# Finer pairwise hand-over of the transposed normalised activations, hi-first projection passes, and reordered work on the scalar and tensor engines

A Trainium2 kernel in raw Bass, reviewed for correctness before it was run.

## The reference

~~~python
import jax, jax.numpy as jnp
from jax import lax
import numpy as np
D_MODEL = 1024
BATCH = 1
SEQ = 256
DEPTH = 2
HEAD_DIM = 64
A_HEADS = 8
A_KV_RANK = 128
IDX_HEADS = 4
IDX_DIM = 64
IDX_TOPK_MAX = 256
B_HEADS = 8
C_HEADS = 16
MOBA_BLOCK = 256
MOBA_TOPK = 3
Q_BLOCK = 128
D_FF = -(-8 * D_MODEL // (3 * 256)) * 256
DEEPNORM_ALPHA = (2 * DEPTH) ** 0.25
DEEPNORM_BETA = (8 * DEPTH) ** -0.25
EVEN_IN = A_HEADS * HEAD_DIM + A_KV_RANK + IDX_HEADS * IDX_DIM + IDX_DIM + IDX_HEADS + 3 * B_HEADS * HEAD_DIM
ODD_IN = 3 * C_HEADS * HEAD_DIM
NEG = -1e30
kernel_name = "hybrid_dsa_stickbreak_moba_deepnorm"
def layer_norm(x, g, b, eps=1e-5):
    xf = x.astype(jnp.float32)
    mu = xf.mean(-1, keepdims=True)
    var = jnp.square(xf - mu).mean(-1, keepdims=True)
    return ((xf - mu) * lax.rsqrt(var + eps) * g.astype(jnp.float32) + b.astype(jnp.float32)).astype(x.dtype)
def rms_norm(x, g, eps=1e-6):
    xf = x.astype(jnp.float32)
    return (xf * lax.rsqrt(jnp.mean(xf * xf, -1, keepdims=True) + eps) * g.astype(jnp.float32)).astype(x.dtype)
def alibi_slopes(n):
    return jnp.asarray(2.0 ** (-8.0 * np.arange(1, n + 1) / n), dtype=jnp.float32)
def to_qblocks(t):
    B, S = t.shape[:2]
    return t.reshape((B, S // Q_BLOCK, Q_BLOCK) + t.shape[2:]).swapaxes(0, 1)
def from_qblocks(t):
    t = t.swapaxes(0, 1)
    return t.reshape((t.shape[0], t.shape[1] * t.shape[2]) + t.shape[3:])
def dsa_attention(q, c_kv, q_idx, k_idx, w_idx, w_uk, w_uv):
    B, S = q.shape[:2]
    topk = min(IDX_TOPK_MAX, S // 4)
    nq = S // Q_BLOCK
    slopes = alibi_slopes(A_HEADS)
    key_pos = jnp.arange(S)
    q_lat = jnp.einsum('bshd,hdr->bshr', q, w_uk)
    def block(args):
        qb, qib, wb, t0 = args
        tq = t0 + jnp.arange(Q_BLOCK)
        causal = key_pos[None, :] <= tq[:, None]
        dots = jnp.einsum('bqhd,bsd->bqhs', qib, k_idx).astype(jnp.float32) * IDX_DIM ** -0.5
        index = jnp.einsum('bqh,bqhs->bqs', wb.astype(jnp.float32), jax.nn.relu(dots))
        index = jnp.where(causal[None], index, NEG)
        _, sel = lax.top_k(index, topk)
        c_sel = jax.vmap(lambda c, i: c[i])(c_kv, sel)
        valid = sel <= tq[None, :, None]
        dist = (tq[None, :, None] - sel).astype(jnp.float32)
        logits = jnp.einsum('bqhr,bqkr->bqhk', qb, c_sel).astype(jnp.float32) * HEAD_DIM ** -0.5
        logits = logits - slopes[None, None, :, None] * dist[:, :, None, :]
        logits = jnp.where(valid[:, :, None, :], logits, NEG)
        p = jax.nn.softmax(logits, axis=-1).astype(c_sel.dtype)
        o_lat = jnp.einsum('bqhk,bqkr->bqhr', p, c_sel)
        return jnp.einsum('bqhr,hrd->bqhd', o_lat, w_uv)
    out = lax.map(block, (to_qblocks(q_lat), to_qblocks(q_idx), to_qblocks(w_idx),
                          jnp.arange(nq, dtype=jnp.int32) * Q_BLOCK))
    return from_qblocks(out)
def stick_breaking_attention(q, k, v):
    B, S = q.shape[:2]
    nq = S // Q_BLOCK
    key_pos = jnp.arange(S)
    def block(args):
        qb, t0 = args
        tq = t0 + jnp.arange(Q_BLOCK)
        strict = (key_pos[None, :] < tq[:, None])[None, None]
        z = jnp.einsum('bqhd,bshd->bhqs', qb, k).astype(jnp.float32) * HEAD_DIM ** -0.5
        log_beta = jax.nn.log_sigmoid(z)
        log_1m = jnp.where(strict, jax.nn.log_sigmoid(-z), 0.0)
        log_rem = lax.cumsum(log_1m, axis=3, reverse=True) - log_1m
        a = jnp.where(strict, jnp.exp(log_beta + log_rem), 0.0)
        return jnp.einsum('bhqs,bshd->bqhd', a.astype(v.dtype), v)
    out = lax.map(block, (to_qblocks(q), jnp.arange(nq, dtype=jnp.int32) * Q_BLOCK))
    return from_qblocks(out)
def moba_attention(q, k, v):
    B, S, H, D = q.shape
    P = MOBA_BLOCK
    nb = -(-S // P)
    kk = min(MOBA_TOPK, nb)
    pad = nb * P - S
    kp = jnp.pad(k, ((0, 0), (0, pad), (0, 0), (0, 0)))
    vp = jnp.pad(v, ((0, 0), (0, pad), (0, 0), (0, 0)))
    k_blk = kp.reshape(B, nb, P, H, D).transpose(0, 3, 1, 2, 4)
    v_blk = vp.reshape(B, nb, P, H, D).transpose(0, 3, 1, 2, 4)
    k_mean = k_blk.astype(jnp.float32).mean(axis=3)
    slopes = alibi_slopes(H)
    nq = S // Q_BLOCK
    q_chunks = q.reshape(B * nq, Q_BLOCK, H, D)
    b_ids = jnp.repeat(jnp.arange(B, dtype=jnp.int32), nq)
    t0s = jnp.tile(jnp.arange(nq, dtype=jnp.int32) * Q_BLOCK, B)
    hidx = jnp.arange(H)[None, :, None]
    blk_off = jnp.arange(P)
    def block(args):
        qb, b, t0 = args
        kb, vb, km = k_blk[b], v_blk[b], k_mean[b]
        tq = t0 + jnp.arange(Q_BLOCK)
        cur = t0 // P
        gate = jnp.einsum('qhd,hnd->qhn', qb.astype(jnp.float32), km)
        gate = jnp.where((jnp.arange(nb) < cur)[None, None, :], gate, NEG)
        _, sel = lax.top_k(gate, kk)
        k_sel = kb[hidx, sel]
        v_sel = vb[hidx, sel]
        k_own = lax.dynamic_index_in_dim(kb, cur, axis=1, keepdims=False)
        v_own = lax.dynamic_index_in_dim(vb, cur, axis=1, keepdims=False)
        scale = HEAD_DIM ** -0.5
        s_sel = jnp.einsum('qhd,qhrpd->qhrp', qb, k_sel).astype(jnp.float32) * scale
        s_own = jnp.einsum('qhd,hpd->qhp', qb, k_own).astype(jnp.float32) * scale
        pos_sel = sel[..., None] * P + blk_off
        pos_own = cur * P + blk_off
        s_sel = s_sel - slopes[None, :, None, None] * (tq[:, None, None, None] - pos_sel).astype(jnp.float32)
        s_own = s_own - slopes[None, :, None] * (tq[:, None, None] - pos_own[None, None, :]).astype(jnp.float32)
        s_sel = jnp.where((sel < cur)[..., None], s_sel, NEG)
        s_own = jnp.where((pos_own[None, :] <= tq[:, None])[:, None, :], s_own, NEG)
        logits = jnp.concatenate([s_sel.reshape(Q_BLOCK, H, kk * P), s_own], axis=-1)
        p = jax.nn.softmax(logits, axis=-1).astype(v.dtype)
        p_sel = p[..., :kk * P].reshape(Q_BLOCK, H, kk, P)
        p_own = p[..., kk * P:]
        return (jnp.einsum('qhrp,qhrpd->qhd', p_sel, v_sel)
                + jnp.einsum('qhp,hpd->qhd', p_own, v_own))
    out = lax.map(block, (q_chunks, b_ids, t0s))
    return out.reshape(B, S, H, D)
def dsa_stick_mixer(x, w_in, kv_norm, w_uk, w_uv, w_out):
    B, S, _ = x.shape
    widths = (A_HEADS * HEAD_DIM, A_KV_RANK, IDX_HEADS * IDX_DIM, IDX_DIM, IDX_HEADS,
              B_HEADS * HEAD_DIM, B_HEADS * HEAD_DIM, B_HEADS * HEAD_DIM)
    cuts = np.cumsum(widths)[:-1].tolist()
    q_a, c_kv, q_idx, k_idx, w_idx, q_b, k_b, v_b = jnp.split(x @ w_in, cuts, axis=-1)
    o_a = dsa_attention(q_a.reshape(B, S, A_HEADS, HEAD_DIM), rms_norm(c_kv, kv_norm),
                        q_idx.reshape(B, S, IDX_HEADS, IDX_DIM), k_idx,
                        w_idx * IDX_HEADS ** -0.5, w_uk, w_uv)
    o_b = stick_breaking_attention(q_b.reshape(B, S, B_HEADS, HEAD_DIM),
                                   k_b.reshape(B, S, B_HEADS, HEAD_DIM),
                                   v_b.reshape(B, S, B_HEADS, HEAD_DIM))
    o = jnp.concatenate([o_a.reshape(B, S, -1), o_b.reshape(B, S, -1)], axis=-1)
    return o @ w_out
def moba_mixer(x, w_in, w_out):
    B, S, _ = x.shape
    q, k, v = jnp.split(x @ w_in, 3, axis=-1)
    shp = (B, S, C_HEADS, HEAD_DIM)
    o = moba_attention(q.reshape(shp), k.reshape(shp), v.reshape(shp))
    return o.reshape(B, S, -1) @ w_out
def swiglu(x, w_gate, w_up, w_down):
    return (jax.nn.silu(x @ w_gate) * (x @ w_up)) @ w_down
def setup_inputs(seed: int = 0) -> dict:
    key = jax.random.key(seed)
    ks = jax.random.split(key, 16)
    n_even = (DEPTH + 1) // 2
    n_odd = DEPTH // 2
    f32 = jnp.float32
    nrm = lambda k, shp, s: jax.random.normal(k, shp, f32) * s
    return {
        "x": jax.random.normal(ks[0], (BATCH, SEQ, D_MODEL), f32),
        "even_w_in": nrm(ks[1], (n_even, D_MODEL, EVEN_IN), D_MODEL ** -0.5),
        "even_kv_norm": 1.0 + nrm(ks[2], (n_even, A_KV_RANK), 0.05),
        "even_w_uk": nrm(ks[3], (n_even, A_HEADS, HEAD_DIM, A_KV_RANK), A_KV_RANK ** -0.5),
        "even_w_uv": nrm(ks[4], (n_even, A_HEADS, A_KV_RANK, HEAD_DIM), A_KV_RANK ** -0.5),
        "even_w_out": nrm(ks[5], (n_even, D_MODEL, D_MODEL), D_MODEL ** -0.5 * DEEPNORM_BETA),
        "odd_w_in": nrm(ks[6], (n_odd, D_MODEL, ODD_IN), D_MODEL ** -0.5),
        "odd_w_out": nrm(ks[7], (n_odd, D_MODEL, D_MODEL), D_MODEL ** -0.5 * DEEPNORM_BETA),
        "ln_mix_g": 1.0 + nrm(ks[8], (DEPTH, D_MODEL), 0.05),
        "ln_mix_b": nrm(ks[9], (DEPTH, D_MODEL), 0.02),
        "ffn_gate": nrm(ks[10], (DEPTH, D_MODEL, D_FF), D_MODEL ** -0.5),
        "ffn_up": nrm(ks[11], (DEPTH, D_MODEL, D_FF), D_MODEL ** -0.5),
        "ffn_down": nrm(ks[12], (DEPTH, D_FF, D_MODEL), D_FF ** -0.5 * DEEPNORM_BETA),
        "ln_ffn_g": 1.0 + nrm(ks[13], (DEPTH, D_MODEL), 0.05),
        "ln_ffn_b": nrm(ks[14], (DEPTH, D_MODEL), 0.02),
    }
def reference(x, even_w_in, even_kv_norm, even_w_uk, even_w_uv, even_w_out, odd_w_in, odd_w_out,
              ln_mix_g, ln_mix_b, ffn_gate, ffn_up, ffn_down, ln_ffn_g, ln_ffn_b):
    h = x
    for i in range(DEPTH):
        j = i // 2
        if i % 2 == 0:
            m = dsa_stick_mixer(h, even_w_in[j], even_kv_norm[j], even_w_uk[j], even_w_uv[j], even_w_out[j])
        else:
            m = moba_mixer(h, odd_w_in[j], odd_w_out[j])
        h = layer_norm(DEEPNORM_ALPHA * h + m, ln_mix_g[i], ln_mix_b[i])
        f = swiglu(h, ffn_gate[i], ffn_up[i], ffn_down[i])
        h = layer_norm(DEEPNORM_ALPHA * h + f, ln_ffn_g[i], ln_ffn_b[i])
    return h
_drawn_inputs = setup_inputs
def setup_inputs(seed=0):
    import zlib
    import numpy as np
    out = dict(_drawn_inputs(seed))
    spreads = {}
    factors = {'even_kv_norm': 8.0}
    for name, (base, spread) in spreads.items():
        noise = np.random.default_rng([zlib.crc32(name.encode()), seed]).standard_normal(out[name].shape)
        drawn = base * np.exp(spread * noise) if base else spread * noise
        out[name] = __import__('jax').numpy.asarray(drawn.astype(out[name].dtype))
    for name, factor in factors.items():
        out[name] = (out[name] * factor).astype(out[name].dtype)
    return out
~~~

## The kernel before

This version passed the check below.

Parts that the change does not touch are left out, as marked.

~~~python
from contextlib import ExitStack
import concourse.bass as bass
from concourse import mybir
F32 = mybir.dt.float32
F32R = mybir.dt.float32r
ALU = mybir.AluOpType
ACT = mybir.ActivationFunctionType
AX_X = mybir.AxisListType.X
P = 128
D = 1024
S = 256
KT = D // P
DH = 64
A_HEADS, B_HEADS, C_HEADS, I_HEADS = 8, 8, 16, 4
GH = 4
TOPK = min(256, S // 4)
DFF = -(-8 * D // (3 * 256)) * 256
FT = DFF // P
PAIRS = FT // 2
ALPHA = (2 * 2) ** 0.25
LN_EPS, RMS_EPS = 1e-5, 1e-6
CW = 2048
HW = CW // 2
RING, RAW = 6, 2
AHEAD = 4
# ... lines 26 to 29 left out
CHUNKS = L1_FFN + 3 * PAIRS
NORM_CHUNK = (L0_OUT + 3, L1_IN - 1, L1_OUT + 3, CHUNKS - 1)
NEG = -1e30
MASKED = -1e38
TAKEN = -3e38
TRI = 3 * P
def build(nc, x, xT, stream, w_uk, w_uv, kv_norm, ln_rows, consts, out):
    with ExitStack() as ctx:
        def sb(name, shape, dt=F32):
            return ctx.enter_context(nc.sbuf_tensor(name, shape, dt))
        def sem(name):
            return ctx.enter_context(nc.semaphore(name))
# ... lines 42 to 66 left out
        bank = [ctx.enter_context(nc.psum_tensor(f"bank{b}", [P, 512], F32)) for b in range(8)]
# ... lines 68 to 118 left out
        acc_done, res_done, stat_done, mv_ready, lnv_ready, rstd_ready, norm_ready = (
            sem("acc_done"), sem("res_done"), sem("stat_done"), sem("mv_ready"), sem("lnv_ready"),
            sem("rstd_ready"), sem("norm_ready"))
        tr0_done, tr1_done, scaled = sem("tr0_done"), sem("tr1_done"), sem("scaled")
        gate_done, silu_ready, amul_ready, ahi_ready, alo_ready = (
            sem("gate_done"), sem("silu_ready"), sem("amul_ready"), sem("ahi_ready"), sem("alo_ready"))
        stored = sem("stored")
        block = ctx.enter_context(nc.Block())
        A_UNITS, B_UNITS = A_HEADS + 4, B_HEADS + 2
        A_FILL = {u: (4 + j // 2, j % 2) for j, u in enumerate((0, 1, 2, 3, 4, 5, 6, 8))}
        B_FILL = {m: (8 + m // 2, m % 2) for m in range(B_UNITS)}
        C_START = (0, 1, 2, 4, 5, 7, 8, 10, 11, 13, 14, 16, 17, 18, 19, 20)
        C_AT = {u: hd for hd, u in enumerate(C_START)}
        C_UNITS = 26
        C_FILL = {u: (3 + j // 2, j % 2) for j, u in enumerate([*range(22), 24, 25])}
        C_NORM = {C_START[GH * g + GH - 1] + 3: g for g in range(4)}
        C_TURN = {u + 2: g for u, g in C_NORM.items()}
        LOOPS = (PAIRS - 3) // 2
        FF_SLOT = [t % 4 for t in range(FT - 2)] + [4, 5]
        TR_BANK = (4, 0, 4)
        def turned_groups(G):
            return G + 1 if G < 2 else G - 1
        def tr_bank(n, t, a):
            return bank[TR_BANK[n] + 2 * t + a][:].rearrange("p (k s) -> p k s", k=4)
        def rows_bank(t):
            return bank[2 * t][:].rearrange("p (t f) -> p t f", t=2)
        @block.sync
        def _(sp):
            half = (slice(0, HW), slice(HW, CW))
            sp.dma_start(raw[:, 0, half[0]], stream[0][:, half[0]]).then_inc(raw_loaded[0][0], 16)
            for j in range(2):
                sp.dma_start(hT[:, 4 * j:4 * j + 4], xT[:, 4 * j:4 * j + 4]).then_inc(xT_loaded[j], 16)
            sp.dma_start(raw[:, 0, half[1]], stream[0][:, half[1]]).then_inc(raw_loaded[0][1], 16)
            for j in range(2):
                sp.dma_start(raw[:, 1, half[j]], stream[1][:, half[j]]).then_inc(raw_loaded[1][j], 16)
            with sp.Fori(1, CHUNKS // RAW) as i:
                for s in range(RAW):
                    for j in range(2):
                        sp.wait_ge(wlo_ready, 2 * RAW * i + (2 * (s - RAW) + j + 1))
                        sp.dma_start(raw[:, s, half[j]], stream[RAW * i + s][:, half[j]]
                                     ).then_inc(raw_loaded[s][j], 16)
            for t in range(2):
                for a in range(2):
                    cols = slice(a * 512, (a + 1) * 512)
                    sp.wait_ge(norm_ready, 12 + 2 * t + a + 1)
                    sp.dma_start(out[t][:, cols], h[:, t, cols]).then_inc(stored, 16)
            sp.wait_ge(stored, 64)
        @block.gpsimd
        def _(pool):
# ... lines 168 to 177 left out
            nc.gpsimd.affine_select(out=diag, in_=diag, pattern=[[0, 2], [-1, P]], compare_op=ALU.is_ge, fill=NEG,
                                    base=0, channel_multiplier=1).then_inc(idx_masked, 1)
            pool.dma_start(h[:], x).then_inc(x_loaded, 16)
            def zero_future(t, done, n, ready):
                blocks = t.rearrange("p (b c) -> p b c", b=3)[:, 0:3:2, :]
                pool.wait_ge(done, n)
                nc.gpsimd.affine_select(out=blocks, in_=blocks, pattern=[[0, 2], [1, P]], compare_op=ALU.is_gt,
                                        fill=0.0, base=0, channel_multiplier=-1).then_inc(ready, 1)
            for m in range(B_UNITS):
                if m < B_HEADS:
# ... lines 188 to 190 left out
            for n in range(4):
                if n % 2 == 0:
                    pool.wait_ge(z_done if n == 0 else scores_done, B_HEADS if n == 0 else A_HEADS + C_HEADS)
                else:
                    pool.wait_ge(norm_ready, 4 * n)
                pool.dma_start(grow, ln_rows[n, 0].partition_broadcast(P)).then_inc(rows_loaded, 16)
                pool.dma_start(brow, ln_rows[n, 1].partition_broadcast(P)).then_inc(rows_loaded, 16)
                if n < 3:
                    for b in range(4):
                        part = (slice(None), slice(2 * b, 2 * b + 2), slice(0, P))
                        pool.wait_ge(hThi0_ready, 4 * n + b + 1)
                        nc.gpsimd.tensor_tensor(hTlo[part], hT[part], hThi[part].bitcast(F32), ALU.subtract
                                                ).then_inc(hTlo0_ready, 1)
        @block.scalar
        def _(act):
            def split_hi_half(c, j, i=0):
                act.wait_ge(raw_loaded[c % RAW][j], 16 * (c // RAW + 1) + 16 * (RING // RAW) * i)
                nc.scalar.copy(whi[:, c % RING, j * HW:(j + 1) * HW], raw[:, c % RAW, j * HW:(j + 1) * HW]
                               ).then_inc(whi_ready, 1)
            def split_hi(c, i=0):
                if c >= RING or not isinstance(i, int):
                    act.wait_ge(chunk_used, c - RING + 1 + RING * i)
                for j in range(2):
                    split_hi_half(c, j, i)
            def evac_proj(c, n, dst, scale=1.0):
                act.wait_ge(chunk_used, c + 1)
                nc.scalar.activation(dst, bank[4 + n % 2][:].rearrange("p (t c) -> p t c", t=2), ACT.Copy,
                                     scale=scale).then_inc(proj_evac, 1)
            def exp_rows(n, hd):
# ... lines 220 to 226 left out
                nc.scalar.activation(p[:, P:TRI], p[:, P:TRI], ACT.Exp, bias=nmax[:, n % 3, 1:2],
                                     accum_out=rsum[:, g % 2, 1, hd % GH:hd % GH + 1]).then_inc(probs_ready, 1)
            def evac_probT(n):
                act.wait_ge(probT_done, n + 1)
                if n >= 2:
                    act.wait_ge(pv_done, n - 1)
                nc.scalar.copy(probT[:, n % 2], bank[1][:, 0:TRI]).then_inc(probT_ready, 1)
            def evac_oT_hi(G, kt):
                if G in (2, 3):
                    act.wait_ge(pv_done, A_HEADS + GH * (G - 1))
                else:
                    act.wait_ge(otr_done, turned_groups(G))
                nc.scalar.copy(oThi[:, kt:kt + 2, :], bank[2 + G % 2][:].rearrange("p (k s) -> p k s", k=2)
                               ).then_inc(oThi_ready, 1)
            def norm_rstd(n, t):
                k = 2 * n + t
                act.wait_ge(mv_ready, k + 1)
                nc.scalar.activation(lnv[:, t:t + 1], mv[:, t, 1:2], ACT.Ln, bias=eps[:, 0:1]).then_inc(lnv_ready, 1)
                act.wait_ge(lnv_ready, k + 1)
                nc.scalar.activation(rstd[:, t:t + 1], lnv[:, t:t + 1], ACT.Exp, scale=-0.5).then_inc(rstd_ready, 1)
            def norm(n):
                norm_rstd(n, 0)
                for b in range(4):
                    part = (slice(None), slice(2 * b, 2 * b + 2), slice(0, P))
                    turned = tr_bank(n, 0, b // 2)[:, 2 * (b % 2):2 * (b % 2) + 2, :]
                    act.wait_ge(tr0_done, 2 * n + b // 2 + 1)
                    nc.scalar.copy(hT[part], turned)
                    nc.scalar.copy(hThi[part], turned).then_inc(hThi0_ready, 1)
                norm_rstd(n, 1)
                split_hi(NORM_CHUNK[n] + AHEAD)
                for a in range(2):
                    act.wait_ge(tr1_done, 2 * n + a + 1)
                    nc.scalar.copy(hThi[:, 4 * a:4 * a + 4, P:S], tr_bank(n, 1, a)).then_inc(hThi_ready, 1)
            act.preload_act_table_set("natural_log_exp_and_others")
            split_hi_half(0, 0)
            for b in range(4):
                act.wait_ge(xT_loaded[b // 2], 16)
                nc.scalar.copy(hThi[:, 2 * b:2 * b + 2], hT[:, 2 * b:2 * b + 2]).then_inc(hThi_ready, 1)
            split_hi_half(0, 1)
            for c in (1, 2):
                split_hi(c)
            act.wait_ge(chunk_used, 1)
            nc.scalar.copy(crawT, bank[4][:, S:2 * S])
            nc.scalar.copy(wT, bank[4][DH:DH + I_HEADS, 0:S])
            nc.scalar.copy(kiT[0:DH], bank[4][0:DH, 0:S])
            nc.scalar.copy(kiT[DH:P], bank[4][0:DH, 0:S]).then_inc(proj_evac, 1)
            split_hi(3)
            evac_proj(1, 1, kT[:, 6:8, :])
            act.wait_ge(widx_done, 1)
            nc.scalar.activation(wq_i, bank[6][:, 0:8].rearrange("p (t i) -> p t i", t=2), ACT.Copy,
                                 scale=I_HEADS ** -0.5).then_inc(widx_ready, 1)
            for i in range(I_HEADS):
                act.wait_ge(dots_done, i + 1)
                nc.scalar.activation(scratch[:, i, :], bank[i][:, 0:TRI], ACT.Relu, scale=DH ** -0.5
                                     ).then_inc(relu_done, 1)
            split_hi(4)
            act.wait_ge(eps_set, 1)
            act.wait_ge(craw_done, 1)
            for t in range(2):
                nc.scalar.activation(prob[:, t, 0:P], craw[:, t], ACT.Square, accum_out=msq[:, t:t + 1]
                                     ).then_inc(msq_ready, 1)
            act.wait_ge(msq_ready, 2)
            nc.scalar.activation(lnv, msq, ACT.Ln, bias=eps[:, 1:2], scale=1.0 / P).then_inc(clnv_ready, 1)
            act.wait_ge(clnv_ready, 1)
            nc.scalar.activation(rstd, lnv, ACT.Exp, scale=-0.5).then_inc(crstd_ready, 1)
            split_hi(5)
            evac_proj(2, 2, qT[:, 4:6, :], DH ** -0.5)
            split_hi(6)
            evac_proj(3, 3, qT[:, 6:8, :], DH ** -0.5)
            split_hi(7)
            act.wait_ge(ctr_done, 1)
            nc.scalar.copy(cT, bank[6][:, 0:S]).then_inc(cT_ready, 1)
            def fill_l0(fill):
                if fill is None:
                    return
                c, half = fill
                if half == 0:
                    split_hi(c + AHEAD)
                elif c < L0_OUT:
                    g, what = (c - 4) // 3, (c - 4) % 3
# ... lines 307 to 312 left out
            for u in range(12):
                if A_FILL.get(u, (0, 0))[1] == 1:
                    fill_l0(A_FILL[u])
                if 0 <= u - 3 < A_HEADS:
                    act.wait_ge(olat_done, u - 2)
                    if u - 3 >= 1:
                        act.wait_ge(pv_done, u - 3)
                    nc.scalar.copy(olT, bank[7][:, 0:S]).then_inc(olat_ready, 1)
                if 0 <= u - 2 < A_HEADS:
                    evac_probT(u - 2)
                if u < A_HEADS:
# ... lines 324 to 326 left out
                    if u == 0:
                        act.wait_ge(idx_step, 2 * I_HEADS)
                    nc.scalar.copy(qlT, bank[6][:, 0:S]).then_inc(qlat_ready, 1)
                if 0 <= u - 1 < A_HEADS:
                    exp_rows(u - 1, u - 1)
# ... lines 332 to 335 left out
            for m in range(B_UNITS):
# ... lines 337 to 346 left out
                if 0 <= m - 1 < B_HEADS:
                    n = m - 1
                    act.wait_ge(rem_done, n + 1)
                    if n >= 3:
                        act.wait_ge(pv_done, A_HEADS + n - 2)
                    nc.scalar.activation(prob[:, n % 3, :], bank[n % 2][:, 0:TRI], ACT.Exp).then_inc(a_exp, 1)
                if m == 1:
# ... lines 354 to 357 left out
            evac_oT_hi(3, 6)
            def ffn_rows(L, base):
                split_hi(base + 4)
                for t in range(2):
                    n = FT * L + t
                    act.wait_ge(chunk_used, base + t + 1)
                    if L:
                        act.wait_ge(amul_ready, n - 1)
                    nc.scalar.activation(sgate[:, t].rearrange("p (t f) -> p t f", t=2), rows_bank(t)[:, :, 0:P],
                                         ACT.Silu).then_inc(silu_ready, 1)
                for t in range(2):
                    act.wait_ge(ff_turned, 2 * L + t + 1)
                    nc.scalar.copy(ahi[:, t, :], bank[2 * t + 1][:, 0:S]).then_inc(ahi_ready, 1)
                split_hi(base + 5)
            def ffn_tile(L, c, t, i=0, more=1, ahi_first=False):
                n = FT * L + t + 4 * i
                act.wait_ge(gate_done, n + 1 - 2 * (L + 1))
# ... lines 375 to 378 left out
                act.wait_ge(amul_ready, n + 1)
                nc.scalar.copy(ahi[:, FF_SLOT[t], :], aful[:, t % 2]).then_inc(ahi_ready, 1)
                if more and ahi_first:
                    split_hi(c + AHEAD, i)
            def ffn(L):
# ... lines 384 to 387 left out
                with act.Fori(0, LOOPS) as i:
                    for j in range(2):
                        c = base + 4 + 3 * j
                        split_hi(c + AHEAD, i)
                        ffn_tile(L, c + 1, 4 + 2 * j, i)
                        ffn_tile(L, c + 2, 5 + 2 * j, i)
                c = base + 4 + RING * LOOPS
                for at in range(4):
                    more = c + at + AHEAD < CHUNKS
                    if at < 2:
                        ffn_tile(L, c + at, 4 + 4 * LOOPS + at, 0, more, at == 1)
                    elif more:
                        split_hi(c + at + AHEAD)
            norm(0)
            act.preload_act_table_set("silu_and_others")
            ffn(0)
            act.preload_act_table_set("natural_log_exp_and_others")
            norm(1)
            def evac_l1(q):
                g, what = q // 3, (q + 2 * (q < 3)) % 3
                dst = (qT[:, 2 * g:2 * g + 2, :], kT[:, 2 * g:2 * g + 2, :], v[:, :, g * S:(g + 1) * S])[what]
                if q == 1:
                    act.wait_ge(norm_ready, 8)
                evac_proj(L1_IN + q, 10 + q, dst, DH ** -0.5 if what == 0 else 1.0)
            for q in range(3):
                split_hi(L1_IN + q + AHEAD)
                evac_l1(q)
            for u in range(C_UNITS):
                if u - 2 in C_AT:
                    evac_probT(A_HEADS + C_AT[u - 2])
                q, half = C_FILL.get(u, (12, 1))
                if half == 1 and q < 12:
                    evac_l1(q)
                if u in C_AT:
                    exp_rows(A_HEADS + C_AT[u], C_AT[u])
                if half == 0:
                    split_hi(L1_IN + q + AHEAD)
                if u in C_TURN:
                    evac_oT_hi(4 + C_TURN[u], 2 * C_TURN[u])
            norm(2)
            act.preload_act_table_set("silu_and_others")
            ffn(1)
            act.preload_act_table_set("natural_log_exp_and_others")
            norm_rstd(3, 0)
            norm_rstd(3, 1)
        @block.vector
        def _(dve):
            def split_lo_half(c, j, i=0):
                cols = slice(j * HW, (j + 1) * HW)
                dve.wait_ge(whi_ready, 2 * c + j + 1 + 2 * RING * i)
                nc.vector.tensor_tensor(wlo[:, c % RING, cols], raw[:, c % RAW, cols],
                                        whi[:, c % RING, cols].bitcast(F32), ALU.subtract).then_inc(wlo_ready, 1)
            def split_lo(c, i=0):
                for j in range(2):
# ... lines 442 to 454 left out
            def normalise(G, ng, pvs):
                b = ng % 2
                dve.wait_ge(pv_done, pvs)
                nc.vector.reciprocal(rinv[:, b], rsum[:, b]).then_inc(rinv_ready, 1)
                dve.wait_ge(rinv_ready, ng + 1)
                nc.vector.tensor_tensor(
# ... lines 461 to 464 left out
            def evac_oT_lo(G, kt):
                dve.wait_ge(oThi_ready, G + 1)
                nc.vector.tensor_tensor(oTlo[:, kt:kt + 2, :], bank[2 + G % 2][:].rearrange("p (k s) -> p k s", k=2),
                                        oThi[:, kt:kt + 2, :].bitcast(F32), ALU.subtract).then_inc(oTlo_ready, 1)
            def norm(n):
                last = n == 3
                if n == 0:
                    dve.wait_ge(x_loaded, 16)
                for t in range(2):
                    k = 2 * n + t
                    for a in range(2):
                        hh = h[:, t, a * 512:(a + 1) * 512]
                        if t and a:
                            dve.wait_ge(chunk_used, NORM_CHUNK[n] + 1)
                        else:
                            dve.wait_ge(acc_done, 3 * n + 2 * t + a + 1)
                        nc.vector.scalar_tensor_tensor(out=hh, in0=hh, scalar=ALPHA, in1=bank[4 + 2 * t + a][:],
                                                       op0=ALU.mult, op1=ALU.add).then_inc(res_done, 1)
                        dve.wait_ge(res_done, 2 * k + a + 1)
                        nc.vector.bn_stats(stats[:, t, 6 * a:6 * a + 6], hh).then_inc(stat_done, 1)
                    dve.wait_ge(stat_done, 2 * k + 2)
                    nc.vector.bn_aggr(mv[:, t], stats[:, t]).then_inc(mv_ready, 1)
                    dve.wait_ge(mv_ready, k + 1)
                    dve.wait_ge(rows_loaded, 32 * (n + 1))
                    for a in range(2):
                        cols = slice(a * 512, (a + 1) * 512)
                        nc.vector.scalar_tensor_tensor(out=h[:, t, cols], in0=h[:, t, cols], scalar=mv[:, t, 0:1],
                                                       in1=grow[:, cols], op0=ALU.subtract, op1=ALU.mult
                                                       ).then_inc(scaled, 1)
                    dve.wait_ge(rstd_ready, k + 1)
                    for a in range(2):
                        cols = slice(a * 512, (a + 1) * 512)
                        dve.wait_ge(scaled, 2 * k + a + 1)
                        nc.vector.scalar_tensor_tensor(out=h[:, t, cols], in0=h[:, t, cols],
                                                       scalar=rstd[:, t:t + 1], in1=brow[:, cols], op0=ALU.mult,
                                                       op1=ALU.add).then_inc(norm_ready, 1)
                if last:
                    return
                for a in range(2):
                    dve.wait_ge(hThi_ready, 4 + 2 * n + a + 1)
                    nc.vector.tensor_tensor(hTlo[:, 4 * a:4 * a + 4, P:S], tr_bank(n, 1, a),
                                            hThi[:, 4 * a:4 * a + 4, P:S].bitcast(F32), ALU.subtract
                                            ).then_inc(hTlo_ready, 1)
                split_lo(NORM_CHUNK[n] + AHEAD)
            split_lo_half(0, 0)
            for b in range(4):
                dve.wait_ge(hThi_ready, b + 1)
                nc.vector.tensor_tensor(hTlo[:, 2 * b:2 * b + 2], hT[:, 2 * b:2 * b + 2],
                                        hThi[:, 2 * b:2 * b + 2].bitcast(F32), ALU.subtract).then_inc(hTlo_ready, 1)
            split_lo_half(0, 1)
            for c in range(1, AHEAD):
                split_lo(c)
            dve.wait_ge(widx_ready, 1)
            cols = (slice(0, P), slice(P, TRI))
            for i in range(I_HEADS):
                dve.wait_ge(relu_done, i + 1)
                for t in range(2):
                    w = wq_i[:, t, i:i + 1]
                    if i == 0:
                        op = nc.vector.tensor_scalar(idx[:, cols[t]], scratch[:, i, cols[t]], w, None, ALU.mult)
                    else:
                        dve.wait_ge(idx_step, 2 * i - 1 + t)
                        op = nc.vector.scalar_tensor_tensor(out=idx[:, cols[t]], in0=scratch[:, i, cols[t]],
                                                            scalar=w, in1=idx[:, cols[t]], op0=ALU.mult,
                                                            op1=ALU.add)
# ... lines 530 to 538 left out
            for r in range(TOPK // 8):
                for t in range(2):
                    if r:
                        dve.wait_ge(topk_step, 4 * r - 1 + t)
                    nc.vector.max(m8[:, t], idx[:, cols[t]]).then_inc(topk_step, 1)
                for t in range(2):
                    dve.wait_ge(topk_step, 4 * r + 1 + t)
# ... lines 546 to 549 left out
            dve.wait_ge(topk_step, 4 * (TOPK // 8))
            nc.vector.tensor_scalar(dsel[:], idx, TAKEN / 1.5, MASKED, ALU.is_gt, ALU.mult).then_inc(dsel_ready, 1)
            dve.wait_ge(dsel_ready, 1)
            nc.vector.tensor_tensor(dsel[:], dsel[:], dcaus, ALU.add).then_inc(dsel_ready, 1)
            dve.wait_ge(dsel_ready, 2)
            for u in range(A_UNITS):
# ... lines 556 to 578 left out
            evac_oT_lo(3, 6)
            def ffn_rows(L, base):
                split_lo(base + 4)
                for t in range(2):
# ... lines 583 to 589 left out
                for t in range(2):
                    dve.wait_ge(ahi_ready, FT * L + t + 1)
                    nc.vector.tensor_tensor(alo[:, t, :], bank[2 * t + 1][:, 0:S], ahi[:, t, :].bitcast(F32),
                                            ALU.subtract).then_inc(alo_ready, 1)
                split_lo(base + 5)
            def ffn_tile(L, c, t, i=0, more=1, alo_first=False):
                n = FT * L + t + 4 * i
                dve.wait_ge(silu_ready, n + 1)
# ... lines 598 to 604 left out
                nc.vector.tensor_tensor(alo[:, FF_SLOT[t], :], aful[:, t % 2], ahi[:, FF_SLOT[t], :].bitcast(F32),
                                        ALU.subtract).then_inc(alo_ready, 1)
                if more and alo_first:
                    split_lo(c + AHEAD, i)
# ... lines 609 to 631 left out
            for u in range(C_UNITS):
# ... lines 633 to 635 left out
                if u in C_NORM:
                    g = C_NORM[u]
                    normalise(4 + g, 2 + g, A_HEADS + B_HEADS + GH * (g + 1))
                if u in C_FILL and C_FILL[u][1] == 1:
                    split_lo(L1_IN + C_FILL[u][0] + AHEAD)
                if u in C_TURN:
# ... lines 642 to 646 left out
        def _(pe):
            mm = nc.tensor.matmul
            HT_PASSES = ((whi, hThi), (whi, hTlo), (wlo, hThi))
            AT_PASSES = ((whi, ahi), (whi, alo), (wlo, ahi))
            def chunk(c, i=0):
                pe.wait_ge(wlo_ready, 2 * c + 2 + 2 * RING * i)
            def cols_out(dst, slot, off, first=False):
                for k in range(KT):
                    if first and k % 2 == 0:
                        pe.wait_ge(hTlo_ready, k // 2 + 1)
                    for j, (w, a) in enumerate(HT_PASSES):
                        last = mm(dst, w[:, slot, off + k * P:off + (k + 1) * P], a[:, k, :],
                                  start=(k == 0 and j == 0), stop=(k == KT - 1 and j == 2))
                return last
            def rows_out(dst, slot, t, n=0):
                for k in range(KT):
                    if n and t == 0 and k % 2 == 0:
                        pe.wait_ge(hTlo0_ready, 4 * (n - 1) + k // 2 + 1)
                    if n and t == 1 and k % 4 == 0:
                        pe.wait_ge(hTlo_ready, 4 + 2 * (n - 1) + k // 4 + 1)
                    for j, (w, a) in enumerate(HT_PASSES):
                        last = mm(dst, a[:, k, t * P:(t + 1) * P], w[:, slot, k * S:(k + 1) * S],
                                  start=(k == 0 and j == 0), stop=(k == KT - 1 and j == 2))
                return last
            def proj_half(c, n, half, is_v):
                if half == 0:
                    chunk(c)
                    if n >= 2:
                        pe.wait_ge(proj_evac, n - 1)
                dst = bank[4 + n % 2][:, half * S:(half + 1) * S]
                if is_v:
                    last = rows_out(dst, c % RING, half)
                else:
                    last = cols_out(dst, c % RING, half * KT * P)
                if half == 1:
                    last.then_inc(chunk_used, 1)
            def out_part(c, kts, t, a, start=False, stop=False):
                for j in range(2):
                    for q, (w, o) in enumerate(AT_PASSES):
                        last = mm(bank[4 + 2 * t + a][:], o[:, kts[j], t * P:(t + 1) * P],
                                  w[:, c % RING, j * D + a * 512:j * D + (a + 1) * 512],
                                  start=(start and q == 0 and j == 0), stop=(stop and q == 2 and j == 1),
                                  skip_group_check=True)
                return last
            def out_chunk(c, kts, start=False):
                for t in range(2):
                    for a in range(2):
                        last = out_part(c, kts, t, a, start)
                last.then_inc(chunk_used, 1)
            def last_out(parts, n, before_end=None, rest=None):
                for c, kts, alos in parts:
                    chunk(c)
                    if alos:
                        pe.wait_ge(alo_ready, alos)
                    end = c == parts[-1][0]
                    for a in range(2):
                        last = out_part(c, kts, 0, a, stop=end)
                        if end:
                            last.then_inc(acc_done, 1)
                for a in range(2):
                    if a == 1 and rest:
                        out_part(rest, (4, 5), 1, 1).then_inc(chunk_used, 1)
                    for c, kts, _ in parts:
                        if a == 1 and before_end and c == parts[-1][0]:
                            before_end()
                        last = out_part(c, kts, 1, a, stop=(c == parts[-1][0]))
                        if a == 1:
                            last.then_inc(chunk_used, 1)
                    if a == 0:
                        last.then_inc(acc_done, 1)
            def transpose_group(G):
                pe.wait_ge(otok_ready, turned_groups(G))
                for k in range(2):
                    for t in range(2):
                        last = nc.tensor.transpose(bank[2 + G % 2][:, k * S + t * P:k * S + (t + 1) * P],
                                                   otok[:, G % 2, t * S + k * P:t * S + (k + 1) * P], ident)
                last.then_inc(otr_done, 1)
            def transpose_probs(n):
                pe.wait_ge(probs_ready, n + 1)
                if n >= 1:
# ... lines 727 to 742 left out
            chunk(0)
            cols_out(bank[4][:, S:2 * S], 0, KT * P).then_inc(chunk_used, 1)
            for half in range(2):
                proj_half(1, 1, half, False)
# ... lines 747 to 786 left out
            for u in range(A_UNITS):
# ... lines 788 to 820 left out
                if u < A_HEADS:
# ... lines 822 to 827 left out
                    mm(bank[6][:, 0:S], ukv[p:p + DH, 0].rearrange("p a b -> p (a b)")[:, (u // 2) * P:(u // 2 + 1) * P],
                       qT[p:p + DH, 4 + u // 2, :], start=True, stop=True).then_inc(qlat_done, 1)
                if u == 9:
                    transpose_group(0)
            for m in range(B_UNITS):
                if m < B_HEADS:
# ... lines 834 to 839 left out
                    mm(z[:, S:TRI], kT[p:p + DH, jt, P:S], qT[p:p + DH, jt, P:S], start=False, stop=False,
                       skip_group_check=True).then_inc(z_done, 1)
                if 0 <= m - 2 < B_HEADS:
                    n = m - 2
                    G = 2 + n // GH
# ... lines 845 to 851 left out
                    mm(o, v[:, 0, vh], a[:, 0:S], start=True, stop=False)
                    mm(o[:, P:S], v[:, 1, vh], a[:, S:TRI], start=False, stop=True).then_inc(pv_done, 1)
                if 0 <= m - 1 < B_HEADS:
                    n = m - 1
# ... lines 856 to 866 left out
            last_out(((L0_OUT + 3, (6, 7), 0),), 0, rest=L0_OUT + 2)
            def norm_transposes(n, t):
                for k in range(KT):
                    if k % 4 == 0:
# ... lines 871 to 873 left out
                    if k % 4 == 3:
                        last.then_inc(tr1_done if t else tr0_done, 1)
            def gate_up_rows(L, c, tile, t):
                if t == 0:
                    chunk(c)
# ... lines 879 to 886 left out
                last.then_inc(ff_turned, 1)
            def gate_up(L, c, t, i=0):
                n = FT * L + t + 4 * i
                chunk(c, i)
                pe.wait_ge(alo_ready if t < 4 else amul_ready, n - 1)
                cols_out(bank[2 * (t % 2)][:, 0:S], c % RING, 0).then_inc(gate_done, 1)
                cols_out(bank[2 * (t % 2) + 1][:, 0:S], c % RING, KT * P).then_inc(chunk_used, 1)
            def down(L, c, p, i=0):
                chunk(c, i)
                pe.wait_ge(alo_ready, FT * L + 2 * p + 2 + 4 * i)
                out_chunk(c, (2 * p % 4, 2 * p % 4 + 1))
            def ffn(L, n):
                base = L0_FFN if L == 0 else L1_FFN
                norm_transposes(n, 0)
                gate_up_rows(L, base, 0, 0)
                norm_transposes(n, 1)
                gate_up_rows(L, base + 1, 1, 0)
                gate_up_rows(L, base, 0, 1)
                gate_up_rows(L, base + 1, 1, 1)
                turn_rows(L, 0)
                for b in range(4, 8):
                    mm(bank[b][:], zeros[:, 0:P], zeros[:], start=True, stop=False, skip_group_check=True)
                turn_rows(L, 1)
                for t in (2, 3):
                    gate_up(L, base + t, t)
                with pe.Fori(0, LOOPS) as i:
                    for j in range(2):
                        c = base + 4 + 3 * j
                        down(L, c, j, i)
                        gate_up(L, c + 1, 4 + 2 * j, i)
                        gate_up(L, c + 2, 5 + 2 * j, i)
                c, p = base + 4 + RING * LOOPS, 2 * LOOPS
                gate_up(L, c, 2 * p + 4)
                gate_up(L, c + 1, 2 * p + 5)
                last_out([(c + 2 + j, FF_SLOT[2 * (p + j):2 * (p + j) + 2], FT * L + 2 * (p + j) + 2)
                          for j in range(3)], n + 1, (lambda: norm_transposes(1, 0)) if L == 0 else None)
            ffn(0, 0)
            chunk(L1_IN)
            pe.wait_ge(proj_evac, 9)
            rows_out(bank[4][:, 0:S], L1_IN % RING, 0, 2)
            norm_transposes(1, 1)
            rows_out(bank[4][:, S:2 * S], L1_IN % RING, 1, 2).then_inc(chunk_used, 1)
            for q in (1, 2):
                for half in range(2):
                    proj_half(L1_IN + q, 10 + q, half, False)
            for u in range(C_UNITS):
                if u in C_TURN and C_TURN[u] == 3:
                    transpose_group(7)
                if u in C_FILL:
                    q, half = C_FILL[u]
                    if q < 12:
                        proj_half(L1_IN + q, 10 + q, half, q % 3 == 2)
                    else:
                        out_half(L1_IN + q, q - 12, half, 4, 22)
                if u - 3 in C_AT:
                    hd = C_AT[u - 3]
                    n = A_HEADS + hd
                    G = 4 + hd // GH
                    if hd % GH == 0:
# ... lines 946 to 958 left out
                if u in C_AT:
                    hd = C_AT[u]
                    n = A_HEADS + hd
                    pe.wait_ge(proj_evac, 10 + 3 * (hd // GH) + (2 if hd >= GH else 3))
                    pe.wait_ge(logits_done, n)
                    p = DH * (hd % 2)
# ... lines 965 to 980 left out
def weight_stream(w_in0, w_out0, w_in1, w_out1, gate, up, down):
# ... lines 982 to 984 left out
    chunks = []
    def add(*parts):
        chunks.append(np.concatenate([p.reshape(P, -1) for p in parts], 1))
    keys = np.concatenate([w_in0[:, ki:ki + DH + I_HEADS], w_in0[:, ki:ki + DH - I_HEADS]], 1)
# ... lines 989 to 1032 left out
def kernel(**inputs):
# ... lines 1034 to 1053 left out
    for k in arrays:
        arrays[k] = np.ascontiguousarray(arrays[k])
        ap[k] = nc.dram_tensor(k, arrays[k].shape, mybir.dt.from_np(arrays[k].dtype), kind="ExternalInput").ap()
    out = nc.dram_tensor("out_0", (2, P, D), F32, kind="ExternalOutput").ap()
# ... lines 1058 to 1063 left out
~~~

## The change

The change lets the row projections after each layer norm start sooner. The second token half of `hThi`/`hTlo` is now produced in four pairs of k-tiles, as the first half already was. `rows_out` issues the two passes that need only `hThi` before the pass that needs `hTlo`, one pair behind. Both first-half FFN tiles now run before the second half is transposed, the transposes of norm 1 follow the last down projection, and two scalar-engine jobs are reordered so that consumers are fed earlier.

~~~diff
--- before.py
+++ after.py
@@ -137,10 +137,10 @@
         FF_SLOT = [t % 4 for t in range(FT - 2)] + [4, 5]
         TR_BANK = (4, 0, 4)
         def turned_groups(G):
             return G + 1 if G < 2 else G - 1
-        def tr_bank(n, t, a):
-            return bank[TR_BANK[n] + 2 * t + a][:].rearrange("p (k s) -> p k s", k=4)
+        def turned_pair(n, t, b):
+            return bank[TR_BANK[n] + 2 * t + b // 2][:, b % 2 * S:(b % 2 + 1) * S].rearrange("p (k s) -> p k s", k=2)
         def rows_bank(t):
             return bank[2 * t][:].rearrange("p (t f) -> p t f", t=2)
         @block.sync
         def _(sp):
@@ -247,17 +247,17 @@
             def norm(n):
                 norm_rstd(n, 0)
                 for b in range(4):
                     part = (slice(None), slice(2 * b, 2 * b + 2), slice(0, P))
-                    turned = tr_bank(n, 0, b // 2)[:, 2 * (b % 2):2 * (b % 2) + 2, :]
+                    turned = turned_pair(n, 0, b)
                     act.wait_ge(tr0_done, 2 * n + b // 2 + 1)
                     nc.scalar.copy(hT[part], turned)
                     nc.scalar.copy(hThi[part], turned).then_inc(hThi0_ready, 1)
                 norm_rstd(n, 1)
                 split_hi(NORM_CHUNK[n] + AHEAD)
-                for a in range(2):
-                    act.wait_ge(tr1_done, 2 * n + a + 1)
-                    nc.scalar.copy(hThi[:, 4 * a:4 * a + 4, P:S], tr_bank(n, 1, a)).then_inc(hThi_ready, 1)
+                for b in range(4):
+                    act.wait_ge(tr1_done, 2 * n + b // 2 + 1)
+                    nc.scalar.copy(hThi[:, 2 * b:2 * b + 2, P:S], turned_pair(n, 1, b)).then_inc(hThi_ready, 1)
             act.preload_act_table_set("natural_log_exp_and_others")
             split_hi_half(0, 0)
             for b in range(4):
                 act.wait_ge(xT_loaded[b // 2], 16)
@@ -269,13 +269,13 @@
             nc.scalar.copy(crawT, bank[4][:, S:2 * S])
             nc.scalar.copy(wT, bank[4][DH:DH + I_HEADS, 0:S])
             nc.scalar.copy(kiT[0:DH], bank[4][0:DH, 0:S])
             nc.scalar.copy(kiT[DH:P], bank[4][0:DH, 0:S]).then_inc(proj_evac, 1)
-            split_hi(3)
             evac_proj(1, 1, kT[:, 6:8, :])
             act.wait_ge(widx_done, 1)
             nc.scalar.activation(wq_i, bank[6][:, 0:8].rearrange("p (t i) -> p t i", t=2), ACT.Copy,
                                  scale=I_HEADS ** -0.5).then_inc(widx_ready, 1)
+            split_hi(3)
             for i in range(I_HEADS):
                 act.wait_ge(dots_done, i + 1)
                 nc.scalar.activation(scratch[:, i, :], bank[i][:, 0:TRI], ACT.Relu, scale=DH ** -0.5
                                      ).then_inc(relu_done, 1)
@@ -412,13 +412,13 @@
             for q in range(3):
                 split_hi(L1_IN + q + AHEAD)
                 evac_l1(q)
             for u in range(C_UNITS):
-                if u - 2 in C_AT:
-                    evac_probT(A_HEADS + C_AT[u - 2])
                 q, half = C_FILL.get(u, (12, 1))
                 if half == 1 and q < 12:
                     evac_l1(q)
+                if u - 2 in C_AT:
+                    evac_probT(A_HEADS + C_AT[u - 2])
                 if u in C_AT:
                     exp_rows(A_HEADS + C_AT[u], C_AT[u])
                 if half == 0:
                     split_hi(L1_IN + q + AHEAD)
@@ -499,12 +499,12 @@
                                                        scalar=rstd[:, t:t + 1], in1=brow[:, cols], op0=ALU.mult,
                                                        op1=ALU.add).then_inc(norm_ready, 1)
                 if last:
                     return
-                for a in range(2):
-                    dve.wait_ge(hThi_ready, 4 + 2 * n + a + 1)
-                    nc.vector.tensor_tensor(hTlo[:, 4 * a:4 * a + 4, P:S], tr_bank(n, 1, a),
-                                            hThi[:, 4 * a:4 * a + 4, P:S].bitcast(F32), ALU.subtract
+                for b in range(4):
+                    part = (slice(None), slice(2 * b, 2 * b + 2), slice(P, S))
+                    dve.wait_ge(hThi_ready, 4 * (n + 1) + b + 1)
+                    nc.vector.tensor_tensor(hTlo[part], turned_pair(n, 1, b), hThi[part].bitcast(F32), ALU.subtract
                                             ).then_inc(hTlo_ready, 1)
                 split_lo(NORM_CHUNK[n] + AHEAD)
             split_lo_half(0, 0)
             for b in range(4):
@@ -658,16 +658,27 @@
                         last = mm(dst, w[:, slot, off + k * P:off + (k + 1) * P], a[:, k, :],
                                   start=(k == 0 and j == 0), stop=(k == KT - 1 and j == 2))
                 return last
             def rows_out(dst, slot, t, n=0):
-                for k in range(KT):
-                    if n and t == 0 and k % 2 == 0:
-                        pe.wait_ge(hTlo0_ready, 4 * (n - 1) + k // 2 + 1)
-                    if n and t == 1 and k % 4 == 0:
-                        pe.wait_ge(hTlo_ready, 4 + 2 * (n - 1) + k // 4 + 1)
+                def products(k, hi):
                     for j, (w, a) in enumerate(HT_PASSES):
-                        last = mm(dst, a[:, k, t * P:(t + 1) * P], w[:, slot, k * S:(k + 1) * S],
-                                  start=(k == 0 and j == 0), stop=(k == KT - 1 and j == 2))
+                        if (a is hThi) == hi:
+                            last = mm(dst, a[:, k, t * P:(t + 1) * P], w[:, slot, k * S:(k + 1) * S],
+                                      start=(k == 0 and j == 0), stop=(k == KT - 1 and not hi))
+                    return last
+                hi_ready, lo_ready, base = ((hThi0_ready, hTlo0_ready, 4 * (n - 1)) if t == 0 else
+                                            (hThi_ready, hTlo_ready, 4 * n))
+                for b in range(KT // 2 + 1):
+                    if b < KT // 2:
+                        if n:
+                            pe.wait_ge(hi_ready, base + b + 1)
+                        for k in (2 * b, 2 * b + 1):
+                            products(k, True)
+                    if b > 0:
+                        if n:
+                            pe.wait_ge(lo_ready, base + b)
+                        for k in (2 * b - 2, 2 * b - 1):
+                            last = products(k, False)
                 return last
             def proj_half(c, n, half, is_v):
                 if half == 0:
                     chunk(c)
@@ -692,9 +703,9 @@
                 for t in range(2):
                     for a in range(2):
                         last = out_part(c, kts, t, a, start)
                 last.then_inc(chunk_used, 1)
-            def last_out(parts, n, before_end=None, rest=None):
+            def last_out(parts, n, rest=None):
                 for c, kts, alos in parts:
                     chunk(c)
                     if alos:
                         pe.wait_ge(alo_ready, alos)
@@ -706,10 +717,8 @@
                 for a in range(2):
                     if a == 1 and rest:
                         out_part(rest, (4, 5), 1, 1).then_inc(chunk_used, 1)
                     for c, kts, _ in parts:
-                        if a == 1 and before_end and c == parts[-1][0]:
-                            before_end()
                         last = out_part(c, kts, 1, a, stop=(c == parts[-1][0]))
                         if a == 1:
                             last.then_inc(chunk_used, 1)
                     if a == 0:
@@ -898,10 +907,10 @@
             def ffn(L, n):
                 base = L0_FFN if L == 0 else L1_FFN
                 norm_transposes(n, 0)
                 gate_up_rows(L, base, 0, 0)
+                gate_up_rows(L, base + 1, 1, 0)
                 norm_transposes(n, 1)
-                gate_up_rows(L, base + 1, 1, 0)
                 gate_up_rows(L, base, 0, 1)
                 gate_up_rows(L, base + 1, 1, 1)
                 turn_rows(L, 0)
                 for b in range(4, 8):
@@ -918,10 +927,11 @@
                 c, p = base + 4 + RING * LOOPS, 2 * LOOPS
                 gate_up(L, c, 2 * p + 4)
                 gate_up(L, c + 1, 2 * p + 5)
                 last_out([(c + 2 + j, FF_SLOT[2 * (p + j):2 * (p + j) + 2], FT * L + 2 * (p + j) + 2)
-                          for j in range(3)], n + 1, (lambda: norm_transposes(1, 0)) if L == 0 else None)
+                          for j in range(3)], n + 1)
             ffn(0, 0)
+            norm_transposes(1, 0)
             chunk(L1_IN)
             pe.wait_ge(proj_evac, 9)
             rows_out(bank[4][:, 0:S], L1_IN % RING, 0, 2)
             norm_transposes(1, 1)
~~~

## The check

The check is the build for the chip, then a run in the instruction-level simulator with its race detector on. The run must end, and the outputs must be finite and agree with the reference within bounds. The ways it can end:

A. it passes
B. a data race: two accesses to the same memory (SBUF, PSUM or DRAM) that nothing orders, a PSUM bank conflict among them
C. a semaphore race: a wait that different increments can meet, or an increment or clear that is not ordered with a wait and can change what the wait sees
D. deadlock or hang: instructions wait on each other for ever, whether the build finds the cycle, the simulator stops, or the run times out
E. NaN or inf turns up in an output or on the way
F. wrong values: finite, but they differ from the reference by more than the check allows
G. a read of memory that was never written or still holds another tile's data, or an access out of bounds
H. the build refuses the kernel: no space, an operand or instruction that the hardware rules do not allow, or a check of the builder such as low-precision accumulation
I. the chip stops the program with an error

## The review, before the run

**Semaphore counts.** `hThi_ready` and `hTlo_ready` each start with four increments for x and now gain four per norm.
- The vector engine waits `4 * (n + 1) + b + 1`, which is 5..8 for norm 0, 9..12 for norm 1 and 13..16 for norm 2.
- `rows_out` takes norm index plus one. With n=1 its base is 4, so it waits 5..8 on both semaphores; with n=2 it waits 9..12. These match.
- For the first half, base `4 * (n - 1)` matches the four `hThi0_ready`/`hTlo0_ready` increments per norm.
- Each semaphore has one incrementing engine.

**`rows_out` arithmetic.** The hi group holds passes j=0 and j=2; the lo group holds j=1. `start` falls on k=0, j=0, the first matmul issued. `stop` falls on lo, k=7, the last one issued at b=4. All 24 products appear once, and only the summation order changes.

**Reuse of `hThi`/`hTlo`.** Writes to columns P:S follow `tr1_done`. The two FFN tiles ahead of `norm_transposes(n, 1)` read only columns 0:P. The lo waits still cover all four pairs, so the next norm overwrites nothing in use.

**Tensor-engine order.** `gate_up_rows(L, base + 1, 1, 0)` writes bank 2, clear of transpose banks 4..7. Chunk base+1 is split before the norm; the norm itself splits base+3. Moving `norm_transposes(1, 0)` after `last_out` only delays banks 0 and 1, and nothing in `last_out` waits on it.

**Scalar-engine order.** In the C loop, `evac_l1` waits on `proj_half`, which opens the tensor engine's unit u. Unit u-1 should need only evacuations from earlier scalar units, so no cycle appears. `split_hi(3)` now follows `widx_done`. That deadlocks only if hidden tensor code needs chunk 3 before the index-weight transpose, which is unlikely because those weights come from chunk 0.

**Removed helper.** `tr_bank` is gone. A leftover use in the hidden lines of `norm_transposes` would break the build, but `TR_BANK` remains for that purpose.

**Least trusted place: the PSUM banks behind `turned_pair(n, 1, b)`.** The bank is `TR_BANK[n] + 2 * t + b // 2`, so pairs 0 and 1 share one bank and pairs 2 and 3 share the next. For norm 0 these are banks 6 and 7.

The scalar engine copies pair 0 (bank 6, columns 0:256) and increments `hThi_ready` to 5. Its wait for pair 1 is `tr1_done >= 1`, already met, so it immediately reads bank 6, columns 256:512. The vector engine wakes on `hThi_ready >= 5` and subtracts `turned_pair(0, 1, 0)`, reading bank 6, columns 0:256. Both touch all 128 partitions. No semaphore orders the vector read of pair 0 against the scalar read of pair 1. Each moves 256 elements per partition, so they overlap in time. The same happens in the second bank and in norms 1 and 2.

The bytes are disjoint, but the Trainium skill's PSUM page says any two engines on one bank and quadrant collide, reads against reads included. The old loop avoided this: the scalar engine finished bank `a` before signalling, then moved to bank a+1 while the vector engine read bank a. Other visible scalar/vector hand-overs, such as `evac_oT_hi`/`evac_oT_lo` and the FFN `ahi`/`alo` pair, also keep the engines on different banks. The first half is safe because the GPSIMD engine subtracts from the SBUF copy `hT`.

The remaining doubt is whether the detector counts two reads as a bank conflict.

A 31%, B 57%, C 1%, D 4%, E 0.5%, F 2%, G 1%, H 3%, I 0.5%.

Forecast: B.

## The result

The version failed with a data race.

~~~text
PsumBankConflict: PSUM bank conflict (core 0): DVE READ(bank6) and the earlier Activation READ(bank6) both use PSUM bank 6, partitions 0-31, and nothing orders them: the earlier instruction is Activation instruction #153 and engine DVE is only synchronized with Activation instructions through #152. Two engines may not access one 2048-byte PSUM bank within the same 32-partition quadrant at the same time, reads included and whether or not their bytes overlap (here partitions 0-127 on Activation and 0-127 on DVE): the bank is one single-ported RAM per partition and the hardware does not arbitrate. On trn2 the NEFF runs to completion and NRT reports TRAINIUM_NC_ERROR_TYPE_PSUM_COLLISION (NRT_EXEC_COMPLETED_WITH_ERR, code 1004), a colliding read can return corrupted data and a colliding Activation or DVE write is mostly dropped; measured for every pairing of a PE write, an Activation read or write and a DVE read or write in one block, clean across quadrants and across banks. Order the two with a semaphore wait, or put them on different banks. (neuron-cc's scheduler fences such pairs, in a pass concourse does not run; Tile serializes the accesses to each PSUM bank.)
Prior Instruction I-530 : ACT TensorCopy wait:S[tr1_done]>=1 out=[dt.float32r@hThi_set+640:[[2048, 128], [256, 2], [1, 128]]] in=[dt.float32@bank6_set+256:[[512, 128], [1, 256]]]  update:S[hThi_ready]++1
Current Instruction I-1427 : DVE TensorTensor wait:S[hThi_ready]>=5 out=[dt.float32r@hTlo_set+128:[[2048, 128], [256, 2], [1, 128]]] in=[dt.float32@bank6_set:[[512, 128], [1, 256]], dt.float32@hThi_set+128:[[2048, 128], [256, 2], [1, 128]]] op=AluOpType.subtract  update:S[hTlo_ready]++1
~~~

## The repair

A later version passed the same check. Against the failing version:

~~~diff
--- before.py
+++ after.py
@@ -496,19 +496,19 @@
                         cols = slice(a * 512, (a + 1) * 512)
                         dve.wait_ge(scaled, 2 * k + a + 1)
                         nc.vector.scalar_tensor_tensor(out=h[:, t, cols], in0=h[:, t, cols],
                                                        scalar=rstd[:, t:t + 1], in1=brow[:, cols], op0=ALU.mult,
                                                        op1=ALU.add).then_inc(norm_ready, 1)
                 if last:
                     return
                 for b in range(4):
                     part = (slice(None), slice(2 * b, 2 * b + 2), slice(P, S))
-                    dve.wait_ge(hThi_ready, 4 * (n + 1) + b + 1)
+                    dve.wait_ge(hThi_ready, 4 * (n + 1) + 2 * (b // 2) + 2)
                     nc.vector.tensor_tensor(hTlo[part], turned_pair(n, 1, b), hThi[part].bitcast(F32), ALU.subtract
                                             ).then_inc(hTlo_ready, 1)
                 split_lo(NORM_CHUNK[n] + AHEAD)
             split_lo_half(0, 0)
             for b in range(4):
                 dve.wait_ge(hThi_ready, b + 1)
                 nc.vector.tensor_tensor(hTlo[:, 2 * b:2 * b + 2], hT[:, 2 * b:2 * b + 2],
                                         hThi[:, 2 * b:2 * b + 2].bitcast(F32), ALU.subtract).then_inc(hTlo_ready, 1)
             split_lo_half(0, 1)
~~~

## Why

The fault is a read of one PSUM bank by two engines with nothing to order them, in the second token half of norms 0, 1 and 2 (norm 3 returns before this loop).

`turned_pair(n, 1, b)` selects bank `TR_BANK[n] + 2 * t + b // 2`. For n=0 and t=1, pairs 0 and 1 lie in bank 6 and pairs 2 and 3 in bank 7. The changed scalar loop copies one pair at a time, and each copy raises `hThi_ready` by one. The vector loop waits `dve.wait_ge(hThi_ready, 4 * (n + 1) + b + 1)` and then reads the same pair from PSUM.

For norm 0 the order of events is as follows.
- The input copies have already left `hThi_ready` at 4.
- The scalar engine copies pair 0 from bank 6 and raises the count to 5.
- Its next wait, `tr1_done` at least `2 * n + b // 2 + 1` = 1, is already met for pair 1, so it goes straight on to the other half of bank 6.
- The count of 5 also releases the vector engine, which reads columns 0:256 of bank 6.

The tool's two instructions match this count.
- The scalar one waits `S[tr1_done]>=1`, reads `bank6_set+256` and writes `hThi_set+640`. Since 640 = 2·256 + 128, that is k-tile 2 in the second half, so b=1.
- The vector one waits `S[hThi_ready]>=5`, reads `bank6_set` and writes `hTlo_set+128`, so b=0.
- The wait covers scalar instruction #152 but not #153, which is the pair 1 copy.

The bytes are disjoint. The rule is about the bank and the quadrant, and both reads cover partitions 0-127.

Before the change one scalar copy covered a whole bank before its increment. When the vector engine read bank `a`, the scalar engine had finished with it.

The repair changes one line, to `4 * (n + 1) + 2 * (b // 2) + 2`. For norm 0 pairs 0 and 1 now wait for 6, and pairs 2 and 3 for 8. Both scalar copies from a bank have completed before the vector engine's first read of it, and any scalar copy still to come in that loop is from the other bank. This is real ordering by completion semaphores, so it cures the conflict and does not only silence the check. The price is that the low part of pairs 0 and 2 waits for one more scalar copy.

`hTlo_ready` still rises four times per norm, so the waits in `rows_out` keep their meaning. The four scalar copies and `turned_pair` also stay, so the finer hand-over of `hThi` to the tensor engine survives.

The rest of the change has nothing to do with the fault and is unaltered in the version that passed. This covers the hi-first order in `rows_out`, the moved `split_hi(3)`, `evac_l1` ahead of `evac_probT`, the `gate_up_rows` order, and `norm_transposes(1, 0)` after `ffn(0, 0)`.

The message shows only bank 6 in norm 0. By the same arithmetic, the wait leaves the same gap for pairs 2 and 3 in bank 7, and for norms 1 and 2 in banks 2, 3 and then 6, 7; none of these was reported on its own (not run). What the repair costs in time is not shown either.

## On a chip

It would do harm on a chip if the two reads overlap. The Trainium skill's PSUM page reports that a ScalarE read against a VectorE read in one bank and quadrant raised the collision error in every measured execute, and that colliding readers mostly got wrong data. The tool message says that the pairing was measured and that a colliding read can return corrupted data; no run of this kernel on a chip is shown.

## The review in hindsight

The forecast was right and named the exact pair. The deciding step was to put bank numbers on the new helper: "pairs 0 and 1 share one bank and pairs 2 and 3 share the next". It then saw that the scalar engine's second wait, `tr1_done >= 1`, was already met when the first increment released the vector engine. Comparison with the old whole-bank loop confirmed that an ordering had been lost.

One step claimed more than it showed: "Each moves 256 elements per partition, so they overlap in time." Equal sizes do not prove overlap. It was not needed, because the missing order alone is the fault.

The 31% left on A rested on whether the detector counts two reads as a conflict. The review had already cited the rule that reads against reads are included.

## What to carry to other kernels

When a PSUM hand-over is split into pieces smaller than a bank, recompute which bank each piece lies in and what the signalling engine does right after each increment. If it goes on to another piece of the same bank and quadrant, that access and the released reader's need an order between them or different banks, even when both accesses are reads of disjoint columns; here the reader was made to wait for both pieces. Check each consumer's own PSUM accesses separately: the tensor engine reads the SBUF copy `hThi` here and kept the finer count in the version that passed.
